# A change to a kernel

A Trainium2 kernel in Tile for eight cores. Each change is traced through the code before it is run; then its result is given, and at the end why.

## The inputs

From the reference program:

~~~python
D_MODEL = 1024
BATCH = 1
SEQ = 1024
DEPTH = 2
HEAD_DIM = 64
BLOCK = 128
WINDOW = 128
GRID_W = 64
A_HEADS = 6
A_KV_HEADS = 2
B_HEADS = 6
B_KV_HEADS = 2
C_HEADS = 6
C_V_DIM = 2 * HEAD_DIM
X_HEADS = 4
MEM_LEN = 256
REL_HEADS = 6
REL_BUCKETS = 32
REL_MAX_DIST = 128
ROPE_THETA = 10000.0
EPS = 1e-6
NEG_INF = -1e30
N_EVEN = (DEPTH + 1) // 2
N_ODD = DEPTH // 2
EVEN_MIX = (A_HEADS + B_HEADS + X_HEADS) * HEAD_DIM
ODD_MIX = C_HEADS * C_V_DIM + X_HEADS * HEAD_DIM
EVEN_SPLITS = (A_HEADS * HEAD_DIM, A_KV_HEADS * HEAD_DIM, A_KV_HEADS * HEAD_DIM,
               B_HEADS * HEAD_DIM, B_KV_HEADS * HEAD_DIM, B_KV_HEADS * HEAD_DIM,
               X_HEADS * HEAD_DIM, EVEN_MIX)
ODD_SPLITS = (C_HEADS * HEAD_DIM, C_HEADS * HEAD_DIM, C_HEADS * HEAD_DIM, C_HEADS * HEAD_DIM,
              C_HEADS * C_V_DIM, X_HEADS * HEAD_DIM, ODD_MIX)
EVEN_IN = sum(EVEN_SPLITS)
ODD_IN = sum(ODD_SPLITS)
kernel_name = "hybrid_window_axial_diff_encoder"
def setup_float32(seed: int = 0) -> dict:
    key = jax.random.key(0)
    ks = jax.random.split(key, 21)
    f32 = jnp.float32
    nrm = lambda k, shape, s: jax.random.normal(k, shape, f32) * s
    gain = lambda k, shape: 1.0 + 0.02 * jax.random.normal(k, shape, f32)
    dinv = D_MODEL ** -0.5
    return {
        "x": nrm(ks[0], (BATCH, SEQ, D_MODEL), 1.0),
        "mem": nrm(ks[1], (BATCH, MEM_LEN, D_MODEL), 1.0),
        "rel_bias": nrm(ks[2], (REL_BUCKETS, REL_HEADS), 0.5),
        "mem_norm": gain(ks[3], (D_MODEL,)),
        "final_norm": gain(ks[4], (D_MODEL,)),
        "even_norm": gain(ks[5], (N_EVEN, D_MODEL)),
        "even_w_in": nrm(ks[6], (N_EVEN, D_MODEL, EVEN_IN), dinv),
        "even_sink": nrm(ks[7], (N_EVEN, A_HEADS), 1.0),
        "even_q_norm": gain(ks[8], (N_EVEN, HEAD_DIM)),
        "even_k_norm": gain(ks[9], (N_EVEN, HEAD_DIM)),
        "even_w_mem_kv": nrm(ks[10], (N_EVEN, D_MODEL, 2 * X_HEADS * HEAD_DIM), dinv),
        "even_w_out": nrm(ks[11], (N_EVEN, EVEN_MIX, D_MODEL), EVEN_MIX ** -0.5),
        "odd_norm": gain(ks[12], (N_ODD, D_MODEL)),
        "odd_w_in": nrm(ks[13], (N_ODD, D_MODEL, ODD_IN), dinv),
        "odd_lambda_q1": nrm(ks[14], (N_ODD, HEAD_DIM), 0.1),
        "odd_lambda_k1": nrm(ks[15], (N_ODD, HEAD_DIM), 0.1),
        "odd_lambda_q2": nrm(ks[16], (N_ODD, HEAD_DIM), 0.1),
        "odd_lambda_k2": nrm(ks[17], (N_ODD, HEAD_DIM), 0.1),
        "odd_subln": gain(ks[18], (N_ODD, C_V_DIM)),
        "odd_w_mem_kv": nrm(ks[19], (N_ODD, D_MODEL, 2 * X_HEADS * HEAD_DIM), dinv),
        "odd_w_out": nrm(ks[20], (N_ODD, ODD_MIX, D_MODEL), ODD_MIX ** -0.5),
    }
def setup_float32(seed=0):
    import zlib
    import numpy as np
    out = dict(_drawn_inputs(seed))
    spreads = {}
    factors = {'mem_norm': 8.0,
     'final_norm': 23.778,
     'even_norm': 8.0,
     'even_sink': 8.0,
     'even_q_norm': 8.0,
     'even_k_norm': 8.0,
     'odd_norm': 4.071,
     'odd_lambda_q1': 200.0,
     'odd_subln': 200.0}
    for name, (base, spread) in spreads.items():
        noise = np.random.default_rng([zlib.crc32(name.encode()), seed]).standard_normal(out[name].shape)
        drawn = base * np.exp(spread * noise) if base else spread * noise
        out[name] = __import__('jax').numpy.asarray(drawn.astype(out[name].dtype))
    for name, factor in factors.items():
        out[name] = (out[name] * factor).astype(out[name].dtype)
    return out
def setup_inputs():
    return {k: jnp.asarray(v).astype(jnp.bfloat16) for k, v in setup_float32(0).items()}
~~~

## The kernel

This version passes the check below. Parts that the changes do not touch are left out, as marked.

~~~python
import math
from contextlib import ExitStack
import ml_dtypes
import numpy as np
import concourse.bass as bass
from concourse import mybir
from concourse.libnrt import PhysicalAddress, get_dma_mask_from_physical, logical_to_physical_core_id
F32 = mybir.dt.float32
BF16 = mybir.dt.bfloat16
F16 = mybir.dt.float16
ALU = mybir.AluOpType
ACTF = mybir.ActivationFunctionType
AX = mybir.AxisListType
PSUM = bass.MemoryType.PSUM
DRAM = bass.MemoryType.DRAM
NEG = -1e30
EPS = 1e-6
GROUPS = [list(range(8))]
LAM_INIT = 0.8 - 0.6 * math.exp(-0.3)
LINE = 2560
WL = 1664
def input_shard_spec():
    c8 = ("core_a", "core_b", "hbm")
    return {
        "x": (None, c8, None),
        "even_w_mem_kv": (None, None, c8),
        "odd_w_mem_kv": (None, None, c8),
    }
def _bucket(rel):
    n = np.abs(rel)
    nf = np.maximum(n, 1).astype(np.float32)
    large = 8 + (
        np.log(nf / np.float32(8)) / np.float32(math.log(16.0)) * np.float32(8)
    ).astype(np.int32)
    large = np.minimum(large, 15)
    return np.where(rel > 0, 16, 0) + np.where(n < 8, n, large)
def _onehot():
    m = np.zeros((33, LINE), np.float32)
    for x in range(2048):
        m[int(_bucket(np.array(1023 - x))), x] = 1.0
    for x in range(2048, 2560):
        rel = 255 - (x - 2048)
        row = int(_bucket(np.array(rel))) if abs(rel) <= 128 else 32
        m[row, x] = 1.0
    return m.astype(ml_dtypes.bfloat16)
# ... lines 46 to 55 left out
def chip_of(arm):
    rank = arm.logical % 8
    return rank, [
        PhysicalAddress.from_phys(logical_to_physical_core_id(arm.logical - rank + q, 0)) for q in range(8)
    ]
def kernel(tc, ins, outs):
    nc = tc.nc
    ET = mybir.EngineType
    with tc.manual_schedule(engines={ET.PE, ET.Activation, ET.DVE, ET.Pool, ET.SP}):
        _body(tc, nc, ins, outs[0])
def _body(tc, nc, ins, out):
    V, S, T, G = nc.vector, nc.scalar, nc.tensor, nc.gpsimd
    P = 128
# ... lines 69 to 76 left out
    with ExitStack() as es:
        cp = es.enter_context(tc.tile_pool(name="cp", bufs=1))
        wp = es.enter_context(tc.tile_pool(name="wp", bufs=2))
        ps_s = es.enter_context(tc.tile_pool(name="ps_s", bufs=2, space=PSUM))
        ps_t = es.enter_context(tc.tile_pool(name="ps_t", bufs=2, space=PSUM))
        ps_o = es.enter_context(tc.tile_pool(name="ps_o", bufs=2, space=PSUM))
        dp = es.enter_context(tc.tile_pool(name="dp", bufs=1, space=DRAM))
        def ctile(shape, dt, name, tag=None):
            return cp.tile(shape, dt, name=name, tag=tag or name)
        def s_tile(shape=(128, 1024)):
            return ps_s.tile(list(shape), F32, name="s", tag="s")
        def t_tile(shape, dt):
            return ps_t.tile(list(shape), dt, name="t", tag="t")
        def o_tile(n=512):
            return ps_o.tile([128, n], F32, name="o", tag="o")
        ld = nc.sync.dma_start
        win = ctile([128, 2, 384], F16, "win", "m5")
        ev = ctile([128, 8, 384], F16, "ev", "eva")
# ... lines 95 to 105 left out
        w0kv = ctile([128, 8, 512], BF16, "w0kv", "t8")
        w0q = ctile([128, 8, 1024], BF16, "w0q", "wq")
        w0g = ctile([128, 8, 1024], BF16, "w0g", "wg")
        mb = ctile([128, 2, 1024], BF16, "mb", "m3")
        wm = ctile([128, 8, 128], BF16, "wm")
        w0d = ins["even_w_in"][0, :, :].rearrange("(k p) c -> p k c", p=128)
        w1d = ins["odd_w_in"][0, :, :].rearrange("(k p) c -> p k c", p=128)
        def ldw(dst, o, src, a, b, step):
            for k in range(0, 8, step):
                ld(out=dst[:, k:k + step, o:o + b - a], in_=src[:, k:k + step, a:b])
        def send(cc, sem, dst, src):
            inc = cc.remote_dma_broadcast_einops(dst, src, remote_sem=sem, repeat="R p f -> S p R f")
            cc.wait_inc(sem, inc, acquire=[dst])
        ld(out=xb[:], in_=ins["x"][0, :, :])
        V.memset(tab[:], NEG)
        warm = ctile([128, 512], F16, "warm", "q32")
        V.memset(warm[:], 0.0)
        S.dma_start(out=idb[:], in_=idb_d[:, :])
        S.dma_start(out=gn[0:8, :], in_=ins["even_norm"][0, :].rearrange("(k p) -> k p", p=128))
        S.dma_start(out=tab[0:32, :], in_=ins["rel_bias"][:, :])
        mhalf = ctile([128, 16], F32, "mhalf")
        G.memset(mhalf[:], -0.5)
        G.dma_start(out=gn[8:16, :], in_=ins["mem_norm"][:].rearrange("(k p) -> k p", p=128))
        G.dma_start(out=idh[:], in_=id_d[:, :])
        G.dma_start(out=gqk[:, 0, :], in_=ins["even_q_norm"][0:1, :].to_broadcast([128, 64]))
        G.dma_start(out=gqk[:, 1, :], in_=ins["even_k_norm"][0:1, :].to_broadcast([128, 64]))
        G.memset(win[:], 0.0)
        ones = ctile([128, 128], F16, "ones")
        G.memset(ones[:], 1.0)
        es0 = es.enter_context(ExitStack())
        cc0 = es0.enter_context(
            tc.collective(replica_groups=GROUPS, shared_outs=[win[:], ev[:], evm[:]], sems=3)
        )
        ld(out=oh[:, 1152:WL], in_=oh_d[:, 2048:LINE])
        ldw(w0kv, 0, w0d, 384, 640, 4)
        pid_s = nc.sync.partition_id()
        ld(out=rope[:].rearrange("p a b -> p (a b)"), in_=rope_d[bass.ds(pid_s * 128, 128), :])
        ldw(w0q, 0, w0d, 0, 384, 4)
        wps = o_tile()
        def warm_pe(n, new=False):
            w = o_tile() if new else wps
            for _ in range(n):
                T.matmul(w[:], ones[:] if new else warm[:, 0:128], wo0[:, 0, 0:512] if new else warm[:], start=True, stop=True)
        def pow_mhalf(dst, src, w):
            G.tensor_tensor(dst, src, mhalf[:, 0:w], op=ALU.pow)
        def rsqrt_mean(dst, ss, n, w):
            V.tensor_scalar(dst, ss, 1.0 / n, EPS, op0=ALU.mult, op1=ALU.add)
            pow_mhalf(dst, dst, w)
        def sumsq(src, dst):
            junk = wp.tile([128, 1024], F16, name="junk", tag="e", bufs=4)
            S.activation(junk[:], src, ACTF.Square, accum_out=dst)
        def copy_out(eng, dst, src):
            if eng is S:
                S.activation(dst, src, ACTF.Copy)
            else:
                eng.tensor_copy(dst, src)
        warm_pe(4)
# ... lines 163 to 165 left out
        sumsq(xb[:], ssx[:, 0:1])
        gT = ctile([128, 16], F32, "gT")
        tp = t_tile([128, 8, 128], BF16)
        for k in range(8):
            T.transpose(tp[:, k, :], xb[:, k * 128:(k + 1) * 128], idb[:])
        gp = t_tile([128, 16], BF16)
        T.transpose(gp[:], gn[:], idb[0:16, 0:16])
        V.tensor_copy(gT[:], gp[:])
        hi0 = ctile([128, 8, 128], F16, "hi0", "n1")
        lo0 = ctile([128, 8, 128], F16, "lo0", "n2")
        xT = ctile([128, 8, 128], BF16, "xT", "yT")
        V.tensor_copy(xT[:], tp[:])
        V.tensor_scalar(rx[:, 0:1], ssx[:, 0:1], 1.0 / 1024, EPS, op0=ALU.mult, op1=ALU.add)
        pow_mhalf(rx[:, 0:1], rx[:, 0:1], 1)
        for k in range(8):
            if k % 3 == 2:
                G.tensor_scalar(hi0[:, k, :], xT[:, k, :], gT[:, k:k + 1], None, op0=ALU.mult)
            else:
                S.activation(hi0[:, k, :], xT[:, k, :], ACTF.Copy, scale=gT[:, k:k + 1])
        biasA = ctile([128, 6, 384], BF16, "biasA", "m6")
        line_sb = ctile([6, WL], BF16, "line_sb", "m2")
        line_d = dp.tile([6, 1152], BF16, name="line_d")
        lineA_d = dp.tile([6, 512], BF16, name="lineA_d")
        def bias_line(a, b, n):
            lp = o_tile()
            T.matmul(lp[0:6, 0:b - a], tab[:], oh[:, a:b], start=True, stop=True)
            copy_out(V if n else S, line_sb[:, a:b], lp[0:6, 0:b - a])
            warm_pe(n)
        bias_line(1152, WL, 3)
        ld(out=lineA_d[:], in_=line_sb[:, 1152:WL])
        ldw(w0kv, 256, w0d, 1024, 1280, 4)
        ldw(w0q, 384, w0d, 640, 1024, 4)
        for k in range(8):
            V.scalar_tensor_tensor(
                lo0[:, k, :], xT[:, k, :], gT[:, k:k + 1], hi0[:, k, :], op0=ALU.mult, op1=ALU.subtract
            )
        V.tensor_scalar(rx8[:, 0:1], rx[:, 0:1], 0.125, None, op0=ALU.mult)
# ... lines 203 to 212 left out
        paym = ctile([128, 384], F16, "paym")
        def proj_hi(ps, w, a, b, klo):
            for k in range(8):
                T.matmul(ps[:, 0:b - a], hi0[:, k, :], w[:, k, a:b], start=(k == 0), stop=(k == 7 and klo == 0))
        def proj_lo(ps, w, a, klo):
            for k in range(8):
                T.matmul(ps[:, 0:klo], lo0[:, k, :], w[:, k, a:a + klo], start=False, stop=(k == 7))
        def rope_combine(dst, t1, t2):
            d = dst.rearrange("p h (s t q) -> p (h s) t q", s=2, t=2)
            a = t1.rearrange("p h (s t q) -> p (h s) t q", s=2, t=2)
            b = t2.rearrange("p h (s t q) -> p (h s) t q", s=2, t=2)
            V.tensor_tensor(d[:, :, 0, :], a[:, :, 0, :], b[:, :, 1, :], op=ALU.subtract)
            V.tensor_tensor(d[:, :, 1, :], b[:, :, 0, :], a[:, :, 1, :], op=ALU.add)
# ... lines 226 to 232 left out
        def k_T(a, dst):
            tk = t_tile([128, 2, 128], F16)
            for i in range(2):
                T.transpose(tk[:, i, :], kst[:, a + i, :, :].rearrange("p a b -> p (a b)"), idh[:])
            V.tensor_copy(dst, tk[:].rearrange("p a b -> p (a b)"))
        qT = ctile([128, 16, 2, 128], F16, "qT", "t8")
        def q_split(src, nh):
            qs = wp.tile([128, 6, 2, 2, 64], F16, name="qs", tag="qs", bufs=2)
            V.tensor_copy(qs[:, 0:nh, 0, 0, :], src)
            V.tensor_tensor(qs[:, 0:nh, 1, 0, :], src, qs[:, 0:nh, 0, 0, :], op=ALU.subtract)
            G.tensor_copy(qs[:, 0:nh, 0, 1, :], qs[:, 0:nh, 0, 0, :])
            G.tensor_copy(qs[:, 0:nh, 1, 1, :], qs[:, 0:nh, 1, 0, :])
            return qs
        def q_T(qs, a, n, h0, eng):
            tq = t_tile([128, n, 2, 128], F16)
            for j in range(n):
                for hl in range(2):
                    T.transpose(tq[:, j, hl, :], qs[:, a + j, hl, :, :].rearrange("p a b -> p (a b)"), idh[:])
            copy_out(eng, qT[:, h0:h0 + n, :, :], tq[:])
        mw = ctile([128, 2, 8, 256], BF16, "mw", "t12")
        mT = mw[:, 0, :, :]
        wmg = mw[:, 1, :, :].rearrange("p k (a c) -> p a k c", a=2)
        tms = [None, None]
        def mem_T(kk):
            tms[kk] = t_tile([128, 4, 256], BF16)
            for k in range(4):
                for t in range(2):
                    c = (kk * 4 + k) * 128
                    T.transpose(tms[kk][:, k, t * 128:(t + 1) * 128], mb[:, t, c:c + 128], idb[:])
        def mem_copy(kk, eng):
            copy_out(eng, mT[:, kk * 4:kk * 4 + 4, :], tms[kk][:])
        nsink = ctile([128, 6], F32, "nsink")
        y0 = ctile([128, 1024], F16, "y0", "n3")
        def exp_rows(dst, src, nm, l, scale=1.0):
            S.activation(dst, src, ACTF.Exp, bias=nm, scale=scale, accum_out=l)
        def e_tile():
            return wp.tile([128, 1024], F16, name="e", tag="e", bufs=4)
        def et_tile():
            return wp.tile([128, 8, 128], F16, name="et", tag="et", bufs=3)
        def probs_T(e, nt, eng):
            tt = t_tile([128, 8, 128], F16)
            for t in range(nt):
                T.transpose(tt[:, t, :], e[:, t * 128:(t + 1) * 128], idh[:])
            et = et_tile()
            copy_out(eng, et[:, 0:nt, :], tt[:, 0:nt, :])
            return et
        def run_units(units, lag_t, lag_pv, after=()):
# ... lines 280 to 293 left out
        def nothing(st=None):
            return st
        def scale_gate(yt, o, r, sg, yc, nh, eng=G):
            n = nh * 64
            tmp = wp.tile([128, 6, 64], F32, name="ftmp", tag="ftmp", bufs=1)
            V.tensor_tensor(
                tmp[:, 0:nh, :], o[:, 0:n].rearrange("p (h c) -> p h c", h=nh),
                r.unsqueeze(2).to_broadcast([128, nh, 64]), op=ALU.mult,
            )
            eng.tensor_tensor(
                yt[:, yc:yc + n], tmp[:, 0:nh, :].rearrange("p h c -> p (h c)"), sg[:, yc:yc + n], op=ALU.mult
            )
        def gate_unit(hT, wf, rhalf, sg):
            x = [None] * 3
            def s(j):
                if j == 0:
                    x[0] = s_tile()
                for k in range(8):
                    T.matmul(
                        x[0][:, j * 512:(j + 1) * 512], hT[:, k, :], wf()[:, k, j * 512:j * 512 + 512],
                        start=(k == 0), stop=(k == 7),
                    )
            def act():
                x[1] = wp.tile([128, 1024], F32, name="th", tag="big", bufs=2)
                S.activation(x[1][:], x[0][:], ACTF.Tanh, scale=rhalf)
                x[2] = wp.tile([128, 1024], F32, name="zr", tag="big", bufs=2)
                S.activation(x[2][:], x[0][:], ACTF.Copy, scale=rhalf)
            def stt():
                V.scalar_tensor_tensor(sg[:], x[1][:], 1.0, x[2][:], op0=ALU.add, op1=ALU.mult)
            return s, act, stt
        def cross_unit(qTf, mkTf, mvf, sg, yt, k=None):
            lx = wp.tile([128, 4], F32, name="xl", tag="xl")
            def s():
                xs = s_tile((128, 4, 256)) if k is None else None
                xs = [xs[:, 0:2, :], xs[:, 2:4, :]] if k is None else [t_tile([128, 2, 256], F32) for _ in range(2)]
                mx = wp.tile([128, 4], F32, name="xmx", tag="xmx")
                for h in range(4):
                    terms = qTf(h)
                    for i, lh in enumerate(terms):
                        T.matmul(
                            xs[h // 2][:, h % 2, :], lh, mkTf(h), start=(i == 0), stop=(i == len(terms) - 1)
                        )
                for j in range(2):
                    V.tensor_reduce(mx[:, 2 * j:2 * j + 2], xs[j][:], axis=AX.X, op=ALU.max, negate=True)
                return xs, mx
            def ex(x):
                xs, mx = x
                e = e_tile()
                for h in range(4):
                    exp_rows(e[:, h * 256:(h + 1) * 256], xs[h // 2][:, h % 2, :], mx[:, h:h + 1], lx[:, h:h + 1])
                return e
            def t(e):
                return probs_T(e, 8, V)
            def pv(et):
                o = o_tile()
                for h in range(4):
                    for t in range(2):
                        T.matmul(
                            o[:, h * 64:h * 64 + 64], et[:, h * 2 + t, :], mvf(h, t), start=(t == 0), stop=(t == 1)
                        )
                V.reciprocal(lx[:], lx[:])
                if k is not None:
                    V.tensor_scalar(lx[:], lx[:], k, None, op0=ALU.mult)
                scale_gate(yt, o, lx[:], sg, 768, 4, V if k is None else G)
            return s, ex, t, pv
        sg0 = ctile([128, 1024], F32, "sg0", "m4")
        nmA = ctile([128, 6], F32, "nmA")
        lA = ctile([128, 6], F32, "lA")
        seA = ctile([128, 6], F32, "seA")
        oA = [None]
        def a_unit(hp):
            a = hp * 2
            def s():
                sp = s_tile((128, 2, 512))
                for j in range(2):
                    h = a + j
                    kv = h // 3
                    sj = sp[:, j, 0:384].rearrange("p (b c) -> p b c", b=3)
                    c = kv * 128
                    for hl in range(2):
# ... lines 374 to 380 left out
                sa = wp.tile([128, 2, 384], F32, name="sa", tag="big", bufs=2)
                for j in range(2):
                    h = a + j
                    V.tensor_tensor_reduce(
                        sa[:, j, :], sp[:, j, 0:384], biasA[:, h, ::-1], -1.0, 3e38, ALU.add, ALU.min, nmA[:, h:h + 1]
                    )
                V.tensor_tensor(nmA[:, a:a + 2], nmA[:, a:a + 2], nsink[:, a:a + 2], op=ALU.min)
                return sa
            def ex(sa):
                e = e_tile()
                for j in range(2):
                    h = a + j
                    exp_rows(e[:, j * 384:(j + 1) * 384], sa[:, j, :], nmA[:, h:h + 1], lA[:, h:h + 1], scale=-1.0)
                return e
            def t(e):
                return probs_T(e, 6, V)
            def pv(et):
                if hp == 0:
                    oA[0] = o_tile()
                o = oA[0]
                for j in range(2):
                    h = a + j
                    kv = h // 3
                    c = 256 + kv * 64
                    for t, v in enumerate((win[:, 0, :], payA[:], win[:, 1, :])):
                        T.matmul(
                            o[:, h * 64:h * 64 + 64], et[:, j * 3 + t, :], v[:, c:c + 64],
                            start=(t == 0), stop=(t == 2),
                        )
            return s, ex, t, pv
        nmB = ctile([128, 6], F32, "nmB")
        lB = ctile([128, 6], F32, "lB")
        oB = [None] * 3
        def b_unit(h):
            kv = h // 3
            def s():
                sp = s_tile()
                for j in range(2):
                    for hl in range(2):
                        T.matmul(
                            sp[:, j * 512:(j + 1) * 512], qT[:, 6 + h, hl, :],
                            ev[:, 4 * j:4 + 4 * j, kv * 128:128 + kv * 128],
                            start=(hl == 0), stop=(hl == 1),
                        )
                V.tensor_reduce(nmB[:, h:h + 1], sp[:], axis=AX.X, op=ALU.max, negate=True)
                return sp
            def ex(sp):
                e = e_tile()
                exp_rows(e[:], sp[:], nmB[:, h:h + 1], lB[:, h:h + 1])
                return e
            def t(e):
                return probs_T(e, 8, S if h in (1, 3) else V)
            def pv(et):
                p = h // 2
                if h % 2 == 0:
                    oB[p] = o_tile()
                o = oB[p]
                for t in range(8):
                    T.matmul(
                        o[:, (h % 2) * 64:(h % 2) * 64 + 64], et[:, t, :], ev[:, t, 256 + kv * 64:320 + kv * 64],
                        start=(t == 0), stop=(t == 7),
                    )
                if h % 2:
                    V.reciprocal(lB[:, h - 1:h + 1], lB[:, h - 1:h + 1])
                    if p < 2:
                        scale_gate(y0, o, lB[:, h - 1:h + 1], sg0, 384 + p * 128, 2)
                    else:
                        for q in range(2):
                            c = 640 + q * 64
                            V.scalar_tensor_tensor(
                                y0[:, c:c + 64], o[:, q * 64:q * 64 + 64], lB[:, 4 + q:5 + q], sg0[:, c:c + 64],
                                op0=ALU.mult, op1=ALU.mult,
                            )
            return s, ex, t, pv
        qT1 = ctile([128, 16, 128], F16, "qT1", "m6")
        mkT0 = ctile([128, 4, 256], F16, "mkT0", "wm")
        mkT1 = ctile([128, 2, 256], F16, "mkT1", "kt")
        mk1n = ctile([128, 2, 4, 64], F16, "mk1n", "kst")
        mv1 = ctile([128, 4, 128], F16, "mv1", "xq32")
        def mem_keys():
            G.tensor_copy(
                mk1n[:].rearrange("p t h c -> p h t c"),
                evm[:, 0:4, 256:384].rearrange("p h (t c) -> p h t c", t=2),
            )
            G.tensor_copy(mv1[:], evm[:, 4:8, 256:384])
            G.memset(qT1[:], 0.0)
            tmk = t_tile([128, 4, 256], F16)
            for h in range(4):
                for t in range(2):
                    T.transpose(tmk[:, h, t * 128:(t + 1) * 128], evm[:, h, t * 128:t * 128 + 128], idh[:])
            V.tensor_copy(mkT0[:], tmk[:])
        def mem_keys1():
            tmk1 = t_tile([128, 2, 256], F16)
            for pr in range(2):
                for t in range(2):
                    T.transpose(
                        tmk1[:, pr, t * 128:(t + 1) * 128],
                        mk1n[:, t, 2 * pr:2 * pr + 2, :].rearrange("p a b -> p (a b)"), idh[:],
                    )
            S.activation(mkT1[:], tmk1[:], ACTF.Copy)
        ys = [y0, None]
        yT0 = ctile([128, 8, 128], F16, "yT0", "yT")
        yTs = [yT0, None]
        def chunk_T(i, a, b, eng):
            dt, ident = (F16, idh) if i == 0 else (BF16, idb)
            ty = t_tile([128, b - a, 128], dt)
            for k in range(a, b):
                T.transpose(ty[:, k - a, :], ys[i][:, k * 128:(k + 1) * 128], ident[:])
            copy_out(eng, yTs[i][:, a:b, :], ty[:])
        pps = [None, None]
        x1h = ctile([128, 1024], F16, "x1h", "xb")
        def out_mm(i, wo, ks, js=(0, 1), start=False, stop=False):
            for j in js:
                if start:
                    pps[j] = s_tile((128, 512))
                    T.matmul(
                        pps[j][:], (idb, idh)[i][:], (xb, x1h)[i][:, j * 512:(j + 1) * 512], start=True, stop=False
                    )
                for k in ks:
                    T.matmul(
                        pps[j][:], yTs[i][:, k, :], wo[:, k, j * 512:(j + 1) * 512],
                        start=False, stop=(stop and k == ks[-1]),
                    )
        xu0 = cross_unit(
            lambda h: [qT[:, 12 + h, 0, :], qT[:, 12 + h, 1, :]],
            lambda h: mkT0[:, h, :],
            lambda h, t: evm[:, 4 + h, t * 128:t * 128 + 64],
            sg0, y0,
        )
        au = [a_unit(h) for h in range(3)]
# ... lines 511 to 536 left out
        ld(out=biasA[:], in_=bass.AP(lA_ap.tensor, lA_ap.offset, [[1, 128], [512, 6], [1, 384]]))
        ld(out=vtt[:], in_=vt_d[bass.ds(pid_s, 1), :].to_broadcast([128, 2]))
        ld(out=sink[:], in_=ins["even_sink"][0:1, :].to_broadcast([128, 6]))
# ... lines 540 to 542 left out
        ld(out=oh[:, 0:1152], in_=oh_d[:, bass.ds(pid_s * 128, 1152)])
        ldw(w0g, 0, w0d, 1536, 2560, 1)
        ld(out=wm[:, :, 0:64], in_=ins["even_w_mem_kv"][0, :, :].rearrange("(k p) c -> p k c", p=128))
        ld(out=wm[:, :, 64:128], in_=ins["odd_w_mem_kv"][0, :, :].rearrange("(k p) c -> p k c", p=128))
        wo0 = ctile([128, 8, 1024], BF16, "wo0", "wo")
        wo0d = ins["even_w_out"][0, :, :].rearrange("(k p) c -> p k c", p=128)
        ldw(wo0, 0, wo0d, 0, 1024, 1)
        w1kv = [ctile([128, 8, 384], BF16, f"w1kv{i}", f"evo{i}") for i in range(4)]
# ... lines 551 to 556 left out
        proj_lo(kb, w0kv, 256, 128)
        S.activation(bk32[:], kb[:, 0:128], ACTF.Copy, scale=rx[:, 0:1])
        ksq = wp.tile([128, 1024], F32, name="ksq", tag="big", bufs=2)
        for h in range(2):
            S.activation(ksq[:, h * 64:h * 64 + 64], bk32[:, h, :], ACTF.Square, accum_out=ssk[:, h:h + 1])
        S.activation(payB[:, 256:384], kb[:, 128:256], ACTF.Copy, scale=rx[:, 0:1])
        q_T(qsA, 0, 3, 0, S)
        q_T(qsA, 3, 3, 3, V)
        for cs in range(2):
            V.tensor_tensor(
                kt[:, cs, :, :], bk32[:], rt[:, 1, cs:cs + 1, :].to_broadcast([128, 2, 64]), op=ALU.mult
            )
        rope_combine(rk32[:], kt[:, 0, :, :], kt[:, 1, :, :])
        rsqrt_mean(rsk[:], ssk[:], 64, 2)
        V.tensor_scalar(biasA[:, :, 256:384], biasA[:, :, 256:384], vtt[:, 0:1], None, op0=ALU.add)
        V.tensor_scalar(biasA[:, :, 0:128], biasA[:, :, 0:128], vtt[:, 1:2], None, op0=ALU.add)
        V.tensor_scalar(nsink[:], sink[:], -1.0, None, op0=ALU.mult)
        qb = o_tile()
# ... lines 575 to 581 left out
        for t in range(2):
            sumsq(mb[:, t, :], ssx[:, 1 + t:2 + t])
        ea0 = au[0][0]()
        proj_lo(qb, w0q, 384, 384)
        k_T(2, payB[:, 0:256])
        send(cc0, cc0.sems[1], ev[:], payB[:])
        mem_T(0)
        V.tensor_scalar(bq32[:], qb[:, 0:384], rx[:, 0:1], None, op0=ALU.mult)
        ea0 = au[0][1](ea0)
        mem_copy(0, S)
        ssq = ctile([128, 6], F32, "ssq")
# ... lines 593 to 596 left out
        bqr = ctile([128, 6, 64], F32, "bqr", "q32")
        G.tensor_tensor(t2[:], bq32[:], rt[:, 0, 1:2, :].to_broadcast([128, 6, 64]), op=ALU.mult)
        V.tensor_tensor(sqj[:], bq32[:], bq32[:], op=ALU.mult)
        V.tensor_reduce(ssq[:], sqj[:], axis=AX.X, op=ALU.add)
        rsqrt_mean(rsq[:], ssq[:], 64, 6)
        xp = s_tile((128, 512))
        proj_hi(xp, w0q, 768, 1024, 256)
        mem_T(1)
        proj_lo(xp, w0q, 768, 256)
        xq32 = ctile([128, 4, 64], F32, "xq32")
        S.activation(xq32[:], xp[:, 0:256], ACTF.Copy, scale=rx8[:, 0:1])
        V.tensor_tensor(t1[:], bq32[:], rt[:, 0, 0:1, :].to_broadcast([128, 6, 64]), op=ALU.mult)
        ea1 = au[1][0]()
        bias_line(0, 512, 0)
        bias_line(512, 1024, 0)
        bias_line(1024, 1152, 0)
        rope_combine(bqr[:], t1[:], t2[:])
        ea1 = au[1][1](ea1)
        mem_copy(1, S)
        def wm_hi(a, b):
            for k in range(a, b):
                G.tensor_scalar(wmg[:, 0, k, :], wm[:, k, :], gT[:, 8 + k:9 + k], None, op0=ALU.mult)
        def wm_lo_g(a, b):
            tmp = ctile([128, 128], F32, "wm_t", "sqj")
            for k in range(a, b):
                G.tensor_scalar(tmp[:], wm[:, k, :], gT[:, 8 + k:9 + k], None, op0=ALU.mult)
                G.tensor_tensor(wmg[:, 1, k, :], tmp[:], wmg[:, 0, k, :], op=ALU.subtract)
        def wm_lo(a, b):
            for k in range(a, b):
                V.scalar_tensor_tensor(
                    wmg[:, 1, k, :], wm[:, k, :], gT[:, 8 + k:9 + k], wmg[:, 0, k, :],
                    op0=ALU.mult, op1=ALU.subtract,
                )
        V.tensor_tensor(bqr[:], bqr[:], rsq[:].unsqueeze(2).to_broadcast([128, 6, 64]), op=ALU.mult)
        qsB = q_split(bqr[:], 6)
        wm_hi(0, 8)
        ta0 = au[0][2](ea0)
        gu = gate_unit(hi0, lambda: w0g, rx8[:, 1:2], sg0)
        gu[0](0)
        ea2 = au[2][0]()
        ta1 = au[1][2](ea1)
        gu[0](1)
        ea2 = au[2][1](ea2)
        gu[1]()
        V.tensor_tensor(seA[:], nmA[:], nsink[:], op=ALU.subtract)
        S.activation(seA[:], seA[:], ACTF.Exp)
        q_T(qsB, 0, 3, 6, V)
        q_T(qsB, 3, 3, 9, S)
        qsX = q_split(xq32[:], 4)
        rsqrt_mean(rx[:, 1:3], ssx[:, 1:3], 1024, 2)
        wm_lo_g(5, 8)
        bu = [b_unit(h) for h in range(6)]
        un = [*bu, xu0]
        st = [None] * 7
        def sm(i):
            st[i] = un[i][0]()
        def ex(i):
            st[i] = un[i][1](st[i])
        def tr(i):
            st[i] = un[i][2](st[i])
        def pv(i):
            un[i][3](st[i])
        ld(out=line_d[:], in_=line_sb[:, 0:1152])
        for i in range(4):
            ldw(w1kv[i], 0, w1d, 768 + 384 * i, 1152 + 384 * i, 4)
        g1 = ctile([128, 1024], BF16, "g1", "gx")
        ld(out=g1[:], in_=ins["odd_norm"][0:1, :].to_broadcast([128, 1024]))
        lv = ctile([128, 4, 64], BF16, "lv")
        for i, n in enumerate(("odd_lambda_q1", "odd_lambda_k1", "odd_lambda_q2", "odd_lambda_k2")):
            ld(out=lv[:, i, :], in_=ins[n][0:1, :].to_broadcast([128, 64]))
        sub = ctile([128, 128], BF16, "sub")
        ld(out=sub[:], in_=ins["odd_subln"][0:1, :].to_broadcast([128, 128]))
        w1q = ctile([128, 8, 1024], BF16, "w1q", "wq")
        ldw(w1q, 0, w1d, 0, 768, 2)
        ldw(w1q, 768, w1d, 2304, 2560, 4)
        sm(0)
        ex(0)
        wm_lo(0, 5)
        V.tensor_tensor(lA[:], lA[:], seA[:], op=ALU.add)
        V.reciprocal(lA[:], lA[:])
        sm(1)
        ta2 = au[2][2](ea2)
        au[0][3](ta0)
        au[1][3](ta1)
        q_T(qsX, 0, 4, 12, S)
        ex(1)
        tr(0)
        gu[2]()
        sm(2)
        au[2][3](ta2)
        scale_gate(y0, oA[0], lA[:], sg0, 0, 6)
        m32 = ctile([128, 2, 128], F32, "m32")
        mp = o_tile(256)
        for t in range(2):
            for hl in range(2):
                for k in range(8):
                    T.matmul(
                        mp[:, t * 128:(t + 1) * 128], mT[:, k, t * 128:(t + 1) * 128], wmg[:, hl, k, :],
                        start=(hl == 0 and k == 0), stop=(hl == 1 and k == 7),
                    )
        for t in range(2):
            S.activation(m32[:, t, :], mp[:, t * 128:(t + 1) * 128], ACTF.Copy, scale=rx[:, 1 + t:2 + t])
        pm0 = paym[:, 0:256].rearrange("p (t a c) -> p t a c", t=2, a=2)
        V.tensor_copy(pm0[:, :, 0, :], m32[:, :, 0:64])
        V.tensor_tensor(pm0[:, :, 1, :], m32[:, :, 0:64], pm0[:, :, 0, :], op=ALU.subtract)
        V.tensor_copy(paym[:, 256:384].rearrange("p (t c) -> p t c", t=2), m32[:, :, 64:128])
        send(cc0, cc0.sems[2], evm[:], paym[:])
        es0.close()
        biasN = ctile([128, 6, 1024], BF16, "biasN", "t12")
        la = line_d[:]
        for h in range(6):
            ld(
                out=biasN[:, h, :],
                in_=bass.AP(la.tensor, la.offset + h * 1152, [[1, 128], [1, 1024]]),
            )
        w1g = ctile([128, 8, 1024], BF16, "w1g", "wg")
        ldw(w1g, 0, w1d, 2560, 3584, 1)
        ex(2)
        tr(1)
        pv(0)
        sm(3)
        ex(3)
        tr(2)
        pv(1)
        lprod = ctile([128, 2, 64], F32, "lprod")
        lsum = ctile([128, 2], F32, "lsum")
        lexp = ctile([128, 2], F32, "lexp")
        lam = ctile([128, 6], F32, "lam")
        lmi = ctile([128, 1], mybir.dt.int32, "lmi")
        diag1 = ctile([128, 128], F16, "diag1")
        gsub = ctile([128, 128], F32, "gsub")
        def lam_a():
            for i in range(2):
                V.tensor_tensor(lprod[:, i, :], lv[:, 2 * i, :], lv[:, 2 * i + 1, :], op=ALU.mult)
            V.tensor_reduce(lsum[:], lprod[:], axis=AX.X, op=ALU.add)
            S.activation(lexp[:], lsum[:], ACTF.Exp)
        def lam_b():
            V.scalar_tensor_tensor(lam[:, 0:1], lexp[:, 0:1], LAM_INIT, lexp[:, 1:2], op0=ALU.add, op1=ALU.subtract)
            V.scalar_tensor_tensor(lam[:, 1:2], lam[:, 0:1], -1.0, lam[:, 0:1], op0=ALU.mult, op1=ALU.max)
            V.tensor_scalar(lam[:, 1:2], lam[:, 1:2], 1.0, None, op0=ALU.max)
            V.tensor_scalar(
                lmi[:], lam[:, 1:2].bitcast(mybir.dt.int32), 0x7F800000, None, op0=ALU.bitwise_and
            )
            V.reciprocal(lam[:, 1:2], lmi[:].bitcast(F32))
            V.scalar_tensor_tensor(lam[:, 2:3], lam[:, 0:1], -1.0, lam[:, 1:2], op0=ALU.mult, op1=ALU.mult)
            V.scalar_tensor_tensor(lam[:, 3:4], lam[:, 1:2], EPS, lam[:, 1:2], op0=ALU.mult, op1=ALU.mult)
            V.tensor_scalar(diag1[:], idh[:], lam[:, 1:2], None, op0=ALU.mult)
            V.tensor_scalar(gsub[:], sub[:], 1.0 - LAM_INIT, None, op0=ALU.mult)
        sm(4)
        chunk_T(0, 0, 3, S)
        ex(4)
        tr(3)
        pv(2)
        sm(5)
        ex(5)
        mem_keys()
        tr(4)
        pv(3)
        chunk_T(0, 3, 4, S)
        sm(6)
        tr(5)
        lam_a()
        ex(6)
        pv(4)
        out_mm(0, wo0, [0, 1, 2, 3], js=(0,), start=True)
        pv(5)
        chunk_T(0, 4, 6, S)
        tr(6)
        lam_b()
        out_mm(0, wo0, [4, 5], js=(0,))
        out_mm(0, wo0, [0, 1, 2, 3, 4, 5], js=(1,), start=True)
        pv(6)
        chunk_T(0, 6, 8, S)
        out_mm(0, wo0, [6, 7], stop=True)
        mem_keys1()
        warm_pe(6, True)
        pay1k = ctile([128, 768], F16, "pay1k", "t1")
        pay1v = ctile([128, 768], F16, "pay1v", "m2")
        ev1k = ctile([128, 2, 8, 384], F16, "ev1k", "eva")
        ev1v = ctile([128, 8, 768], F16, "ev1v", "evb")
        es1 = es.enter_context(ExitStack())
        cc1 = es1.enter_context(tc.collective(replica_groups=GROUPS, shared_outs=[ev1k[:], ev1v[:]], sems=3))
        h1 = ctile([128, 1024], F16, "h1", "n2")
        hT1 = ctile([128, 8, 128], F16, "hT1", "n1")
        ss1 = ctile([128, 4], F32, "ss1")
        r1 = ctile([128, 4], F32, "r1")
        ms1 = ctile([128, 2], F32, "ms1")
        rd = ctile([128, 2, 128], F16, "rd")
        rbc = ctile([128, 128], F32, "rbc")
        def half(t, j):
            return t[:, j * 512:(j + 1) * 512]
        def sq(i, j):
            junk = wp.tile([128, 1024], F16, name="junk", tag="e", bufs=4)
            S.activation(junk[:, 0:512], pps[j][:], ACTF.Square, accum_out=ss1[:, 2 * i + j:2 * i + j + 1])
        def x_rsqrt(i):
            V.tensor_tensor(ss1[:, 2 * i:2 * i + 1], ss1[:, 2 * i:2 * i + 1], ss1[:, 2 * i + 1:2 * i + 2], op=ALU.add)
            V.tensor_scalar(ms1[:, i:i + 1], ss1[:, 2 * i:2 * i + 1], 1.0 / 1024, EPS, op0=ALU.mult, op1=ALU.add)
            pow_mhalf(r1[:, 2 * i:2 * i + 1], ms1[:, i:i + 1], 1)
        for j in range(2):
            sq(0, j)
            V.tensor_tensor(half(h1, j), pps[j][:], half(g1, j), op=ALU.mult)
        for j in range(2):
            th1 = t_tile([128, 4, 128], F16)
            for k in range(4):
                T.transpose(th1[:, k, :], h1[:, (4 * j + k) * 128:(4 * j + k + 1) * 128], idh[:])
            copy_out(S if j else V, hT1[:, 4 * j:4 * j + 4, :], th1[:])
        x_rsqrt(0)
        G.tensor_scalar(lam[:, 4:5], ms1[:, 0:1], 4.0 / 128, None, op0=ALU.mult)
# ... lines 805 to 808 left out
        def proj1_T(ps, w, o, blocks):
            for i in blocks:
                for k in range(8):
                    T.matmul(
                        ps[:, i * 128:(i + 1) * 128], w[:, k, o + i * 128:o + (i + 1) * 128], hT1[:, k, :],
                        start=(k == 0), stop=(k == 7),
                    )
        kp = [o_tile() for _ in range(2)]
        proj1_T(kp[0], w1kv[0], 0, range(3))
        rps = t_tile([128, 128], F32)
        for i in range(2):
            T.matmul(rps[:], ones[:], rd[:, i, :], start=(i == 0), stop=(i == 1))
        S.activation(rbc[:], rps[:], ACTF.Copy)
        def k_send(j):
            V.tensor_tensor(
                pay1k[:, j * 384:(j + 1) * 384].rearrange("p (a b) -> p a b", a=3),
                kp[j][:, 0:384].rearrange("p (a b) -> p a b", a=3),
                rbc[:].unsqueeze(1).to_broadcast([128, 3, 128]), op=ALU.mult,
            )
            send(cc1, cc1.sems[j], ev1k[:, j], pay1k[:, j * 384:(j + 1) * 384])
        k_send(0)
        copy_out(S, half(x1h, 0), pps[0][:])
        copy_out(S, half(x1h, 1), pps[1][:])
        proj1_T(kp[1], w1kv[1], 0, range(3))
        k_send(1)
        qd = qT1[:].rearrange("p (a b) q -> p a b q", b=2)
# ... lines 835 to 844 left out
        def v_proj(j):
            vp = o_tile()
            for k in range(8):
                T.matmul(
                    vp[:, 0:384], hT1[:, k, :], w1kv[2 + j][:, k, :], start=(k == 0), stop=(k == 7),
                )
            return vp
        def v_out(j, vp):
            S.activation(pay1v[:, j * 384:(j + 1) * 384], vp[:, 0:384], ACTF.Copy, scale=r1[:, 0:1])
# ... lines 854 to 858 left out
        def gate_half(j):
            gps = o_tile()
            for k in range(8):
                T.matmul(gps[:], hT1[:, k, :], w1g[:, k, j * 512:(j + 1) * 512], start=(k == 0), stop=(k == 7))
            return gps
        def gate_th(j, gps):
            S.activation(half(th1, j), gps[:], ACTF.Tanh, scale=r1[:, 1:2])
        def gate_stt(j, gps):
            V.scalar_tensor_tensor(half(sg1, j), half(th1, j), 1.0, gps[:], op0=ALU.add, op1=ALU.mult)
            a, n = (0, 4) if j == 0 else (512, 2)
            s3 = sg1[:, a:a + n * 128].rearrange("p (h e) -> p h e", h=n)
            G.tensor_tensor(s3, s3, gsub[:].unsqueeze(1).to_broadcast([128, n, 128]), op=ALU.mult)
# ... lines 871 to 886 left out
        def c_unit(h):
            def s(i):
# ... lines 889 to 898 left out
                else:
                    sb = wp.tile([128, 1024], F32, name="sb", tag="big", bufs=2)
# ... lines 901 to 903 left out
                return eC[:, h % 4 * 2 + i, :] if h % 4 < 2 else e_tile()[:], sb, j12
            def ex(x):
                e, sb, j12 = x
                exp_rows(e, sb[:], nmC[:, j12:j12 + 1], lC[:, j12:j12 + 1], scale=-1.0)
            def diag(es_):
                l1, l2 = lC[:, h:h + 1], lC[:, 6 + h:7 + h]
                V.tensor_tensor(ll[:, h:h + 1], l1, lam[:, 2:3], op=ALU.mult)
                V.reciprocal(cC[:, h:h + 1], l2)
                d2 = wp.tile([128, 128], F16, name="d2", tag="d2")
                V.tensor_scalar(d2[:], idh[:], cC[:, h:h + 1], ll[:, h:h + 1], op0=ALU.mult, op1=ALU.mult)
                G.tensor_tensor(elC[:, h:h + 1], l1, l1, op=ALU.mult)
                G.tensor_scalar(elC[:, h:h + 1], elC[:, h:h + 1], lam[:, 5:6], None, op0=ALU.mult)
                return d2
            def t_half(es_, d2, et, half):
                tt = t_tile([128, 4, 128], F32)
                for t in range(4):
                    c = (half * 4 + t) * 128
                    T.matmul(tt[:, t, :], es_[0][0][:, c:c + 128], diag1[:], start=True, stop=False)
                    T.matmul(tt[:, t, :], es_[1][0][:, c:c + 128], d2[:], start=False, stop=True)
                copy_out(S if half == 0 else V, et[:, half * 4:half * 4 + 4, :], tt[:])
            def pv(et):
                oC[h] = o_tile(128)
                o = oC[h][:]
                for t in range(8):
                    T.matmul(
                        o, et[:, t, :], ev1v[:, t, h * 128:(h + 1) * 128], start=(t == 0), stop=(t == 7)
                    )
                sqj1 = wp.tile([128, 128], F16, name="sqj1", tag="sqj1")
                S.activation(sqj1[:], o, ACTF.Square, accum_out=ssC[:, h:h + 1])
            def gated():
                oc[h] = wp.tile([128, 128], F32, name="oc", tag="oc", bufs=3)
                V.tensor_tensor(oc[h][:], oC[h][:], sg1[:, h * 128:(h + 1) * 128], op=ALU.mult)
            def fin():
                rv = rvC[:, h:h + 1]
                G.tensor_scalar(rv, ssC[:, h:h + 1], lam[:, 4:5], elC[:, h:h + 1], op0=ALU.mult, op1=ALU.add)
                pow_mhalf(rv, rv, 1)
            def fin_y():
                c = h * 128
                E = G if h < 3 else V
                E.tensor_scalar(y1[:, c:c + 128], oc[h][:], rvC[:, h:h + 1], None, op0=ALU.mult)
# ... lines 944 to 948 left out
        def cs(h, i):
            es_[h] = (es_[h] or []) + [cu[h][0](i)]
        def ce(h, i):
            cu[h][1](es_[h][i])
        def ct(h, j):
            if j == 0:
                ets[h] = et_tile()
            cu[h][3](es_[h], d2s[h], ets[h], j)
        def cd(h):
            d2s[h] = cu[h][2](es_[h])
        def cpv(h):
            cu[h][4](ets[h])
        def cg(h):
            cu[h][7]()
        def cy(h):
            cu[h][6]()
        q_proj(6, 8, t_tile([128, 256], F32))
# ... lines 966 to 980 left out
        send(cc1, cc1.sems[2], ev1v[:], pay1v[:])
        gf = ctile([128, 1024], BF16, "gf", "gx")
        ld(out=gf[:], in_=ins["final_norm"][:].unsqueeze(0).to_broadcast([128, 1024]))
        wo1 = ctile([128, 8, 1024], BF16, "wo1", "wo")
        S.activation(wo1[0:1, 0, 0:8], pay1v[0:1, 384:392], ACTF.Copy)
        wo1d = ins["odd_w_out"][0, :, :].rearrange("(k p) c -> p k c", p=128)
        ldw(wo1, 0, wo1d, 0, 1024, 1)
        ce(1, 1)
        cd(0)
# ... lines 990 to 1020 left out
        ce(5, 0)
        cy(0)
        cpv(1)
        cg(1)
# ... lines 1025 to 1027 left out
        ct(3, 1)
        ce(5, 1)
        cy(1)
        g1_ = gate_half(1)
        cd(5)
        cpv(2)
        cg(2)
        cu[2][5]()
        evo = ctile([128, 8, 1024], BF16, "evo", "wg")
        es2 = es.enter_context(ExitStack())
        pieces = [0, 16, 48, 80, 112, 128]
        cc2 = es2.enter_context(tc.collective(replica_groups=GROUPS, shared_outs=[evo[:]], sems=5))
        ct(4, 0)
        ct(4, 1)
        gate_th(1, g1_)
        gate_stt(1, g1_)
        ct(5, 0)
        cy(2)
        cpv(3)
        cg(3)
        cu[3][5]()
        ct(5, 1)
        xu1[3](xt)
        chunk_T(1, 0, 3, S)
        cpv(4)
        out_mm(1, wo1, [0, 1], start=True)
        cg(4)
        cu[4][5]()
        cy(3)
        cpv(5)
        cg(5)
        cu[5][5]()
        chunk_T(1, 3, 4, S)
        chunk_T(1, 6, 8, S)
        out_mm(1, wo1, [2, 3, 6, 7])
        cy(4)
        chunk_T(1, 4, 5, S)
        cy(5)
        chunk_T(1, 5, 6, V)
        for j in range(2):
            out_mm(1, wo1, [4, 5], js=(j,), stop=True)
        xg = ctile([128, 512], F32, "xg", "m3")
        fo = ctile([128, 1024], BF16, "fo", "n1")
        sq(1, 0)
        sq(1, 1)
        x_rsqrt(1)
        V.tensor_tensor(xg[:], pps[1][:], half(gf, 1), op=ALU.mult)
        V.scalar_tensor_tensor(half(fo, 0), pps[0][:], r1[:, 2:3], half(gf, 0), op0=ALU.mult, op1=ALU.mult)
        S.activation(half(fo, 1), xg[:], ACTF.Copy, scale=r1[:, 2:3])
        for arm in tc.SwitchCoreId([mybir.EngineType.Pool, mybir.EngineType.SP], n=128):
            rank, chip = chip_of(arm)
            masks = [get_dma_mask_from_physical(p.phys, chip[0].phys) for p in chip]
            if rank:
                for i in range(5):
                    a, b = pieces[i:i + 2]
# ... lines 1083 to 1085 left out
                    )
            else:
                ld(out=out[0, 0:128, :], in_=fo[:])
                cc2.wait_entry_barrier(synchronizes=[evo[:]])
                o4 = out[0, 128:1024, :].rearrange("(r p) f -> p r f", p=128)
                for i in range(5):
                    a, b = pieces[i:i + 2]
                    cc2.wait_inc(cc2.sems[i], sum(m.bit_count() for m in masks[1:]), acquire=[evo[a:b]])
                    ld(out=o4[a:b], in_=evo[a:b, 1:8, :])
        es2.close()
~~~

## The check

Each version is built for the chip and then run in the instruction-level simulator with its race detector on. The run must end, and the outputs must be finite and agree with the reference within bounds. A version can fail by a data race, a semaphore race, a deadlock, NaN or inf, wrong values, a read of memory that it has not written, or a refusal by the build. The simulator fills memory that was never written with NaN and refuses most reads of bytes that still belong to an earlier tile. Tile gives a tile its slot at its first write; tiles of one tag take their slots in the order in which the code first writes them, while other ready work may be reordered; a deadlock over slots is found when the kernel is built.

## Change 1, to the kernel above

~~~diff
--- before.py
+++ after.py
@@ -132,6 +132,8 @@
         G.memset(win[:], 0.0)
         ones = ctile([128, 128], F16, "ones")
         G.memset(ones[:], 1.0)
+        zero = ctile([128, 1], F32, "zero")
+        G.memset(zero[:], 0.0)
         es0 = es.enter_context(ExitStack())
         cc0 = es0.enter_context(
             tc.collective(replica_groups=GROUPS, shared_outs=[win[:], ev[:], evm[:]], sems=3)
@@ -314,9 +316,9 @@
                         start=(k == 0), stop=(k == 7),
                     )
             def act():
-                x[1] = wp.tile([128, 1024], F32, name="th", tag="big", bufs=2)
+                x[1] = sg
                 S.activation(x[1][:], x[0][:], ACTF.Tanh, scale=rhalf)
-                x[2] = wp.tile([128, 1024], F32, name="zr", tag="big", bufs=2)
+                x[2] = ctile([128, 1024], F32, "zr", "m3")
                 S.activation(x[2][:], x[0][:], ACTF.Copy, scale=rhalf)
             def stt():
                 V.scalar_tensor_tensor(sg[:], x[1][:], 1.0, x[2][:], op0=ALU.add, op1=ALU.mult)
@@ -422,11 +424,14 @@
                             ev[:, 4 * j:4 + 4 * j, kv * 128:128 + kv * 128],
                             start=(hl == 0), stop=(hl == 1),
                         )
-                V.tensor_reduce(nmB[:, h:h + 1], sp[:], axis=AX.X, op=ALU.max, negate=True)
-                return sp
-            def ex(sp):
+                sb = wp.tile([128, 1024], F32, name="sb", tag="big", bufs=2)
+                V.tensor_tensor_reduce(
+                    sb[:], sp[:], zero[:].to_broadcast([128, 1024]), -1.0, 3e38, ALU.add, ALU.min, nmB[:, h:h + 1]
+                )
+                return sb
+            def ex(sb):
                 e = e_tile()
-                exp_rows(e[:], sp[:], nmB[:, h:h + 1], lB[:, h:h + 1])
+                exp_rows(e[:], sb[:], nmB[:, h:h + 1], lB[:, h:h + 1], scale=-1.0)
                 return e
             def t(e):
                 return probs_T(e, 8, S if h in (1, 3) else V)
@@ -615,7 +620,10 @@
         mem_copy(1, S)
         def wm_hi(a, b):
             for k in range(a, b):
-                G.tensor_scalar(wmg[:, 0, k, :], wm[:, k, :], gT[:, 8 + k:9 + k], None, op0=ALU.mult)
+                if k < 4:
+                    S.activation(wmg[:, 0, k, :], wm[:, k, :], ACTF.Copy, scale=gT[:, 8 + k:9 + k])
+                else:
+                    G.tensor_scalar(wmg[:, 0, k, :], wm[:, k, :], gT[:, 8 + k:9 + k], None, op0=ALU.mult)
         def wm_lo_g(a, b):
             tmp = ctile([128, 128], F32, "wm_t", "sqj")
             for k in range(a, b):
@@ -646,7 +654,7 @@
         rsqrt_mean(rx[:, 1:3], ssx[:, 1:3], 1024, 2)
         wm_lo_g(5, 8)
         bu = [b_unit(h) for h in range(6)]
-        un = [*bu, xu0]
+        un = [*bu[0:5], xu0, bu[5]]
         st = [None] * 7
         def sm(i):
             st[i] = un[i][0]()
@@ -657,34 +665,20 @@
         def pv(i):
             un[i][3](st[i])
         ld(out=line_d[:], in_=line_sb[:, 0:1152])
-        for i in range(4):
+        for i in range(3):
             ldw(w1kv[i], 0, w1d, 768 + 384 * i, 1152 + 384 * i, 4)
-        g1 = ctile([128, 1024], BF16, "g1", "gx")
-        ld(out=g1[:], in_=ins["odd_norm"][0:1, :].to_broadcast([128, 1024]))
-        lv = ctile([128, 4, 64], BF16, "lv")
-        for i, n in enumerate(("odd_lambda_q1", "odd_lambda_k1", "odd_lambda_q2", "odd_lambda_k2")):
-            ld(out=lv[:, i, :], in_=ins[n][0:1, :].to_broadcast([128, 64]))
-        sub = ctile([128, 128], BF16, "sub")
-        ld(out=sub[:], in_=ins["odd_subln"][0:1, :].to_broadcast([128, 128]))
-        w1q = ctile([128, 8, 1024], BF16, "w1q", "wq")
-        ldw(w1q, 0, w1d, 0, 768, 2)
-        ldw(w1q, 768, w1d, 2304, 2560, 4)
         sm(0)
+        wm_lo(0, 5)
         ex(0)
-        wm_lo(0, 5)
-        V.tensor_tensor(lA[:], lA[:], seA[:], op=ALU.add)
-        V.reciprocal(lA[:], lA[:])
         sm(1)
         ta2 = au[2][2](ea2)
         au[0][3](ta0)
         au[1][3](ta1)
+        ex(1)
+        au[2][3](ta2)
+        sm(2)
         q_T(qsX, 0, 4, 12, S)
-        ex(1)
         tr(0)
-        gu[2]()
-        sm(2)
-        au[2][3](ta2)
-        scale_gate(y0, oA[0], lA[:], sg0, 0, 6)
         m32 = ctile([128, 2, 128], F32, "m32")
         mp = o_tile(256)
         for t in range(2):
@@ -701,6 +695,18 @@
         V.tensor_tensor(pm0[:, :, 1, :], m32[:, :, 0:64], pm0[:, :, 0, :], op=ALU.subtract)
         V.tensor_copy(paym[:, 256:384].rearrange("p (t c) -> p t c", t=2), m32[:, :, 64:128])
         send(cc0, cc0.sems[2], evm[:], paym[:])
+        S.activation(w1kv[3][0:1, 0::4, 0:4], paym[0:1, 0:8].rearrange("p (a b) -> p a b", a=2), ACTF.Copy)
+        ldw(w1kv[3], 0, w1d, 1920, 2304, 4)
+        g1 = ctile([128, 1024], BF16, "g1", "gx")
+        ld(out=g1[:], in_=ins["odd_norm"][0:1, :].to_broadcast([128, 1024]))
+        lv = ctile([128, 4, 64], BF16, "lv")
+        for i, n in enumerate(("odd_lambda_q1", "odd_lambda_k1", "odd_lambda_q2", "odd_lambda_k2")):
+            ld(out=lv[:, i, :], in_=ins[n][0:1, :].to_broadcast([128, 64]))
+        sub = ctile([128, 128], BF16, "sub")
+        ld(out=sub[:], in_=ins["odd_subln"][0:1, :].to_broadcast([128, 128]))
+        w1q = ctile([128, 8, 1024], BF16, "w1q", "wq")
+        ldw(w1q, 0, w1d, 0, 768, 2)
+        ldw(w1q, 768, w1d, 2304, 2560, 4)
         es0.close()
         biasN = ctile([128, 6, 1024], BF16, "biasN", "t12")
         la = line_d[:]
@@ -711,6 +717,10 @@
             )
         w1g = ctile([128, 8, 1024], BF16, "w1g", "wg")
         ldw(w1g, 0, w1d, 2560, 3584, 1)
+        V.tensor_tensor(lA[:], lA[:], seA[:], op=ALU.add)
+        V.reciprocal(lA[:], lA[:])
+        gu[2]()
+        scale_gate(y0, oA[0], lA[:], sg0, 0, 6)
         ex(2)
         tr(1)
         pv(0)
@@ -743,31 +753,32 @@
             V.tensor_scalar(diag1[:], idh[:], lam[:, 1:2], None, op0=ALU.mult)
             V.tensor_scalar(gsub[:], sub[:], 1.0 - LAM_INIT, None, op0=ALU.mult)
         sm(4)
-        chunk_T(0, 0, 3, S)
+        chunk_T(0, 0, 4, S)
         ex(4)
         tr(3)
         pv(2)
+        mem_keys()
         sm(5)
         ex(5)
-        mem_keys()
         tr(4)
         pv(3)
-        chunk_T(0, 3, 4, S)
         sm(6)
         tr(5)
-        lam_a()
         ex(6)
         pv(4)
+        lam_a()
+        chunk_T(0, 4, 5, S)
         out_mm(0, wo0, [0, 1, 2, 3], js=(0,), start=True)
         pv(5)
-        chunk_T(0, 4, 6, S)
         tr(6)
         lam_b()
-        out_mm(0, wo0, [4, 5], js=(0,))
-        out_mm(0, wo0, [0, 1, 2, 3, 4, 5], js=(1,), start=True)
+        out_mm(0, wo0, [4], js=(0,))
+        out_mm(0, wo0, [0, 1, 2, 3, 4], js=(1,), start=True)
         pv(6)
         chunk_T(0, 6, 8, S)
-        out_mm(0, wo0, [6, 7], stop=True)
+        out_mm(0, wo0, [6, 7])
+        chunk_T(0, 5, 6, V)
+        out_mm(0, wo0, [5], stop=True)
         mem_keys1()
         warm_pe(6, True)
         pay1k = ctile([128, 768], F16, "pay1k", "t1")
@@ -1040,9 +1051,9 @@
         ct(4, 0)
         ct(4, 1)
         gate_th(1, g1_)
+        cy(2)
         gate_stt(1, g1_)
         ct(5, 0)
-        cy(2)
         cpv(3)
         cg(3)
         cu[3][5]()
@@ -1059,11 +1070,14 @@
         cu[5][5]()
         chunk_T(1, 3, 4, S)
         chunk_T(1, 6, 8, S)
-        out_mm(1, wo1, [2, 3, 6, 7])
+        out_mm(1, wo1, [2])
+        out_mm(1, wo1, [3])
         cy(4)
         chunk_T(1, 4, 5, S)
+        out_mm(1, wo1, [6])
         cy(5)
         chunk_T(1, 5, 6, V)
+        out_mm(1, wo1, [7])
         for j in range(2):
             out_mm(1, wo1, [4, 5], js=(j,), stop=True)
         xg = ctile([128, 512], F32, "xg", "m3")
~~~

### Trace

1. Inventory, in diff order.
 - New `zero` [128,1] F32, set by Pool.
 - `gate_unit.act`: Tanh goes into `sg`, the Copy into `zr` (tag "m3"). Tag "big" loses two tiles.
 - `b_unit`: the max becomes `tensor_tensor_reduce` into `sb` (tag "big", bufs=2), and the exp reads `sb` with scale -1.
 - `wm_hi`: k<4 on ScalarE.
 - `un`: `xu0` at index 5, `bu[5]` at 6.
 - The `w1kv[3]`, `g1`, `lv`, `sub`, `w1q` loads go behind the `paym` send, with a one-partition ScalarE write into `w1kv[3]` before them.
 - The `lA` sum, `gu[2]()` and A `scale_gate` move after the `w1g` load. `q_T(qsX…)`, `wm_lo` and `au[2][3]` are reordered.
 - `mem_keys()` moves before `sm(5)`; chunks of `yT0` and the `out_mm` calls are regrouped.
 - Layer 1: `cy(2)` before `gate_stt(1)`; `out_mm(1, …)` split.

2. `zero`: `G.memset(zero[:], 0.0)` fills all 128 partitions long before `sm(0)`. The operand `zero[:].to_broadcast([128, 1024])` is a step-0 read in SBUF, and the other tensor input `sp[:]` is in PSUM, so there is only one PSUM input, as the Trainium skill's PSUM page requires on VectorE. Output `sb` is F32 in SBUF. Space grows by one tiny tile.

3. Is the sign right? In `a_unit` the same form gives `sa = -(s + bias)`, reduced by min to minus the maximum. Here `sb = -(sp + 0)` and `nmB = min(sb) = -max(sp)`. Then `Exp(scale=-1.0 * sb + nmB) = exp(sp - max)`, the old value. The accumulator is `nmB[:, h:h + 1]`, F32, one column per head. Values agree.

4. Tag "big", bufs=2, in first-write order: `ksq`, sa0, sa1, sa2, sb0, sb1, sb2, and so on. sb0 takes sa1's slot, released by `ea1 = au[1][1](ea1)`. sb1 takes sa2's, released by `ea2 = au[2][1](ea2)`. sb2 needs sb0, read by `ex(0)`, which stands before `sm(1)`. sb3 needs sb1: `ex(1)` precedes `sm(2)`. sb4 needs sb2: `ex(2)` precedes `sm(3)`. The last, for b5 at `sm(6)`, needs sb3, read in `ex(3)`. Every release is earlier in the program than the claim.

5. `zr` on "m3" (bufs=1, 4096 bytes; `mb` is 2·1024·2 = 4096). Does `mb` still have readers at `gu[1]()`? Its readers are `sumsq(mb[:, t, :], …)`, `mem_T(0)` and `mem_T(1)`, all written before `gu[1]()`. The next printed owner, `xg`, comes after `gu[2]()` has read `zr`. Other owners in unprinted lines cannot be seen.

6. Tanh into `sg0`: S writes it, and `V.scalar_tensor_tensor(sg[:], x[1][:], 1.0, x[2][:] …)` then runs in place, same address element for element, so nothing is overtaken. Is gate data read before `gu[2]()`? The first reader is `scale_gate(y0, oA[0], …)`, directly below it; the first later readers are in `pv(1)`. `x[0]` in PSUM is released by the two ScalarE reads in `gu[1]()`, so b0's `s_tile` has a slot.

7. `wm_hi` on ScalarE: `wmg[:, 0, k, :]` is [128,128], as is `wm[:, k, :]`, and the scale is `gT[:, 8 + k:9 + k]`, F32 per partition. The low half is formed from the rounded high half: `wm_lo(0,5)` subtracts `wmg[:, 0, k, :]`, so whichever engine rounds, the pair sums correctly. `wm_lo(0, 5)` and `wm_lo_g(5, 8)` cover k=0..7 and stand before the `mp` matmuls.

8. `w1kv[3][0:1, 0::4, 0:4]` selects k=0 and 4, shape [1,2,4]; `paym[0:1, 0:8]` with a=2 is [1,2,4]. `paym` columns 0..7 are written by `V.tensor_copy(pm0[:, :, 0, :], …)`. Each `ldw` of step 4 (k 0:4 and 4:8) overwrites a marked place, so both loads follow the ScalarE write and replace all of it. Can SP stall in a cycle? It waits on `paym`, hence on `mp`, `mT`, `wmg`, hence on `mb`, `wm` and `gT`; `wm` is loaded earlier on SP and none of the printed inputs depends on a load behind the marker. `lv`, `sub`, `g1`, `w1q` are read by `lam_a`, `lam_b`, `half(g1, j)` and the layer-1 projections, all later.

9. Pool "o", two slots. `oA` stays live across `mp = o_tile(256)`, so two are live. `pv(0)` then needs a slot: `mp`'s is released by the ScalarE reads into `m32`, and `oA`'s by `scale_gate(y0, oA[0], …)`, which VectorE meets before `tr(1)`. VectorE's preceding `pm0` work waits only for `m32`, and that for `mp`. At the tail, `pv(4)` claims oB2, `pv(5)` (now `xu0`) claims the other slot after oB1's readers in `pv(3)`, and `pv(6)` (head 5) reuses `oB[2]` through `h % 2`. Two live, no third claim until `warm_pe(6, True)`, after both are read.

10. "s" slots: xs at `sm(5)`, b5 at `sm(6)`, then `pps[0]` and `pps[1]`. xs is released by `ex(5)`, before `pps[0]`; b5's by its VectorE reduction, before `pps[1]`. "e" (4) and "et" (3): ta0, ta1, ta2 are used by `au[0..2][3]` before `tr(0)` claims another. `tr(6)` follows `pv(4)`, leaving `st[5]` and its own.

11. `xu0` at index 5 reads `mkT0`, written by `V.tensor_copy(mkT0[:], tmk[:])` in `mem_keys()`, which now precedes `sm(5)`. `qT[:, 12 + h]` comes from `q_T(qsX, 0, 4, 12, S)`, before `tr(0)`. `mkT0` takes "wm" after `wm`'s last reader `wm_lo`; `qT1` takes "m6" after `biasA`'s last read in `ea2`. `evm` arrives by the send already issued; each core sends before its PE reaches `mem_keys`, so no core waits on one that is itself waiting to send.

12. `y0` against its chunks. `chunk_T(0, 0, 4, S)` reads columns 0..511: 0..383 from the A gate, 384..511 from p=0 in `pv(1)`; both precede `sm(4)`. Chunk 4 (512..639) comes from `pv(3)`. Chunks 6,7 come from `pv(5)`. Chunk 5 (640..767) comes from `pv(6)`, and `chunk_T(0, 5, 6, V)` stands after it.

13. Sums: j=0 gets 0..3, 4, 6, 7, 5 and j=1 gets 0..4, 6, 7, 5, each once. Only the opening identity matmul has start, and `[5]` carries stop. In layer 1: 0,1 then 2, 3, 6, 7, then 4,5 with stop; `chunk_T(1, 6, 8, S)` precedes `[6]` and `[7]`. `pps` sit in separate slots, so no start clears a neighbour's bits.

14. `cy(2)` earlier: it needs `oc[2]` from `cg(2)` and `rvC` from `cu[2][5]()`, both printed above `ct(4, 0)`. Three "oc" slots: `cg(3)` needs oc0, read in `cy(0)`. `lam_a` and `lam_b` keep their order.

15. Weighing: nothing above leads to a failure. The riskiest new access is `zr` on `mb`'s bytes, closed by `mem_T(1)` and both `sumsq(mb…)` standing before `gu[1]()`. Next is `sm(5)` reading `mkT0`, closed by the moved `mem_keys()`. The unprinted lines that might use "m3" or "m4" leave some doubt. The forecast is that the version passes.

Verdict before the run: it passes the check (chance of passing: 86 in 100).

### Result

The version passed the check.

## Why change 1 passed

A near version deadlocked:

~~~text
concourse.bass_interp.DeadlockException: Deadlock detected!
Tile sb_976 (needed by I-977, InstCustomDveAnt from kernel.py::428) is waiting for a slot of tag 'big' of pool 'wp' (bufs=2); all of that tag's slots are held by th_928, zr_930.
If the tiles on a line above must be live at the same time, raise bufs= for their tag or give some of them another tag.
Core 0, ins I-978, InstTensorScalarPtr from kernel.py::634 deadlocked waiting for instruction I-977, InstCustomDveAnt from kernel.py::428 to start in instruction I-978
Core 0, ins I-979, InstTensorScalarPtr from kernel.py::634 deadlocked waiting for instruction I-978, InstTensorScalarPtr from kernel.py::634 to start in instruction I-979
[cut]
~~~

From that version to this one:

~~~diff
--- before.py
+++ after.py
@@ -317,7 +317,7 @@
                     )
             def act():
-                x[1] = wp.tile([128, 1024], F32, name="th", tag="big", bufs=2)
+                x[1] = sg
                 S.activation(x[1][:], x[0][:], ACTF.Tanh, scale=rhalf)
-                x[2] = wp.tile([128, 1024], F32, name="zr", tag="big", bufs=2)
+                x[2] = ctile([128, 1024], F32, "zr", "m3")
                 S.activation(x[2][:], x[0][:], ACTF.Copy, scale=rhalf)
             def stt():
~~~

The place most easily broken is tag "big" of pool `wp`, with `bufs=2`. `b_unit` now claims a "big" tile `sb` inside `sm(0)`, which the kernel before the change did not: there scores went from PSUM straight to `exp_rows`. `gate_unit.act` runs earlier, at `gu[1]()`, and its two results stay live until `gu[2]()`. On VectorE's queue `gu[2]()` stands after `sm(0)`, both before and after this change.

In the near version those results were "big" tiles. The message says so: `sb_976` waits for a slot, and both are held by `th_928` and `zr_930`. Counted from the hunk headers of the first diff, line 428 is the `V.tensor_tensor_reduce` of `b_unit` and line 634 the `V.scalar_tensor_tensor` of `wm_lo`. I-977 is therefore the first head's, since I-978 behind it belongs to `wm_lo(0, 5)`. The only instruction that frees `th` and `zr` lies further back on that same in-order queue, so it never starts.

`x[1] = sg` and `ctile([128, 1024], F32, "zr", "m3")` take both off the tag. `sb` then follows only `sa` tiles and earlier `sb` tiles, whose readers come first. The deciding rule, from the message and the settled slot facts: a claim must not wait for a release issued behind it on its own in-order queue. The old kernel's `th` and `zr` were safe because nothing claimed "big" between `gu[1]()` and `gu[2]()`.

On a chip. No chip run of this version is shown, and a pass in the simulator leaves that open.

The trace in hindsight. Step 4 decided it: the "big" order it lists has no `th` or `zr`, and each release it names precedes its claim. It did not say that `gu[2]()` standing after `sm(0)` is what made leaving both of them on the tag a deadlock. Steps 5 and 6 checked the replacement homes.

Step 10 is false in "`tr(6)` follows `pv(4)`, leaving `st[5]` and its own": `pv(5)` also precedes `tr(6)`, so by then only its own "et" tile has a reader to come.

Step 14 rested on left-out lines, since the tuple `c_unit` returns is not printed. The pass settles the doubt about other owners of "m3" and "m4" for the simulator.

To carry over. When a unit gains a tile on a shared tag, list the tiles still live on that tag at the new claim, and, if they hold all of its slots, check that at least one of them can be freed without an instruction that stands behind the claim on the claiming engine's in-order queue.
